# A change to a kernel

A Trainium2 kernel in Tile. Each change is traced through the code before it is run; then its result is given, and at the end why.

## The inputs

From the reference program:

~~~python
D_MODEL = 1024
BATCH = 1
SEQ = 256
DEPTH = 2
MEM_LEN = 256
SSM_WIDTH = D_MODEL // 2
SSM_GROUP = 16
SSM_GROUPS = SSM_WIDTH // SSM_GROUP
SSM_STATE = 64
DIFF_WIDTH = D_MODEL - SSM_WIDTH
DIFF_HEADS = 4
DIFF_V_DIM = DIFF_WIDTH // DIFF_HEADS
DIFF_QK_DIM = DIFF_V_DIM // 2
MIX_WIDTH = SSM_WIDTH + DIFF_WIDTH
IN_PROJ_WIDTH = SSM_WIDTH + 3 * DIFF_WIDTH
XATTN_HEADS = 4
XATTN_HEAD_DIM = D_MODEL // XATTN_HEADS
D_FF = ((8 * D_MODEL // 3 + 127) // 128) * 128
NUM_BUCKETS = 32
MAX_DISTANCE = 128
Q_BLOCK = 128
EPS = 1e-6
kernel_name = "hybrid_s5_diffattn_macaron_decoder"
~~~

The reference program's inputs, by name, type and shape:

~~~text
x: float32 [1, 256, 1024]
mem: float32 [1, 256, 1024]
rel_bias: float32 [32, 4]
ffn1_norm: float32 [2, 1024]
ffn1_w_gate: float32 [2, 1024, 2816]
ffn1_w_up: float32 [2, 1024, 2816]
ffn1_w_down: float32 [2, 2816, 1024]
mix_norm: float32 [2, 1024]
w_in: float32 [2, 1024, 2048]
ssm_lambda_re: float32 [2, 32, 64]
ssm_lambda_im: float32 [2, 32, 64]
ssm_b_re: float32 [2, 32, 64, 16]
ssm_b_im: float32 [2, 32, 64, 16]
ssm_c_re: float32 [2, 32, 16, 64]
ssm_c_im: float32 [2, 32, 16, 64]
ssm_d: float32 [2, 32, 16]
ssm_log_dt: float32 [2, 32]
ssm_w_glu: float32 [2, 512, 1024]
ssm_b_glu: float32 [2, 1024]
ssm_out_norm: float32 [2, 512]
diff_lambda_q1: float32 [2, 64]
diff_lambda_k1: float32 [2, 64]
diff_lambda_q2: float32 [2, 64]
diff_lambda_k2: float32 [2, 64]
diff_subln: float32 [2, 128]
w_out: float32 [2, 1024, 1024]
xattn_norm: float32 [2, 1024]
mem_norm: float32 [2, 1024]
xattn_wq: float32 [2, 1024, 1024]
xattn_wkv: float32 [2, 1024, 2048]
xattn_wo: float32 [2, 1024, 1024]
ffn2_norm: float32 [2, 1024]
ffn2_w_gate: float32 [2, 1024, 2816]
ffn2_w_up: float32 [2, 1024, 2816]
ffn2_w_down: float32 [2, 2816, 1024]
final_norm: float32 [1024]
~~~

## The kernel

This version passes the check below. Parts that the changes do not touch are left out, as marked.

~~~python
import heapq
import math
from contextlib import ExitStack, contextmanager
import numpy as np
import concourse.bass as bass
import concourse.tile as tile
from concourse import mybir
from concourse.masks import make_identity
F32 = mybir.dt.float32
F32R = mybir.dt.float32r
BF16 = mybir.dt.bfloat16
I32 = mybir.dt.int32
AF = mybir.ActivationFunctionType
ALU = mybir.AluOpType
AX = mybir.AxisListType
L = 2
D = 1024
T = 256
DFF = 2816
NCH = DFF // 256
EPS = 1e-6
NGAIN = 45
GOFF = {"ffn1": 0, "mix": 8, "xattn": 16, "mem": 24, "ffn2": 32, "ssm": 40, "sub": 44}
MAGIC = 12582912.0
NUM_BUCKETS = 32
MAX_DISTANCE = 128
NEG = -1.0e30
LAG = 2
N_RAW = 4
N_W = 5
N_S4 = 12
LEAD = 5.0
STEP = 1.28
MARGIN = 0.3
def rel_bucket(n):
    n = np.maximum(n, 0)
    half = NUM_BUCKETS // 2
    nf = np.maximum(n, 1).astype(np.float32)
    large = half + (
        np.log(nf / np.float32(half)) / np.float32(math.log(MAX_DISTANCE / half)) * np.float32(NUM_BUCKETS - half)
    ).astype(np.int32)
    return np.where(n < half, n, np.minimum(large, NUM_BUCKETS - 1))
def host_constants():
    oh = np.zeros((33, 384), np.float32)
    for x in range(383):
        rel = 255 - x
        oh[int(rel_bucket(np.array(rel))) if rel >= 0 else 32, x] = 1.0
    cst = np.zeros((128, 144), np.float32)
    cst[:, 0:64] = np.arange(64, dtype=np.float32)
    cst[:, 65:128] = 1.0
    for e in range(2):
        cst[64 * e:64 * e + 16, 128:144] = np.eye(16, dtype=np.float32)
    return oh, cst
def stream_plan():
    plan = []
    for l in range(L):
        def ffn(nm):
            for j in range(NCH):
                for kp in range(4):
                    plan.append((nm + "_gu", l, 4 * j + kp, "A", (nm, l, 2 * kp), 4 if j == 0 else 1))
                if j >= LAG:
                    for f in range(2):
                        plan.append((nm + "_dn", l, 2 * (j - LAG) + f, "B", None, 1))
            for n in range(2 * (NCH - LAG), 2 * NCH):
                plan.append((nm + "_dn", l, n, "B", None, 2 * LAG))
        def chunk(nm, c, norm, skew):
            for kp in range(4):
                plan.append((nm, l, 4 * c + kp, "A", (norm, l, 2 * kp), skew))
        ffn("ffn1")
        for c in range(4):
            chunk("w_in", c, "mix", 4 if c == 0 else 1)
        for c in range(2):
            chunk("wkv", c, "mem", 1)
        for k in range(4):
            plan.append(("w_glu", l, k, "B", None, 4))
        for k in (4, 5, 6, 7, 0, 1, 2, 3):
            plan.append(("w_out", l, k, "B", ("ssm", l, k) if k < 4 else ("sub", l, 0), 4))
        for c in range(2):
            chunk("wq", c, "xattn", 4 if c == 0 else 1)
        for c in range(2, 4):
            chunk("wkv", c, "mem", 1)
        for k in range(8):
            plan.append(("wo", l, k, "B", None, 4))
        ffn("ffn2")
    need, at, i = [], 0.0, 0
    while i < len(plan):
        n = plan[i][5]
        need += [at + STEP * k for k in range(n)]
        at += 2 * STEP * n
        i += n
    return plan, need
class Task:
    def __init__(self, gen, now):
        self.gen, self.t, self.done, self.waiters = gen, now, False, []
        self.pe = -1.0
class Clock:
    def __init__(self, nc):
        self.nc = nc
        self.now = 0.0
        self.busy = {"act": 0.0, "dve": 0.0, "pool": 0.0}
        self.heap = []
        self.seq = 0
        self.main = Task(None, 0.0)
        self.cur = self.main
        self.table = None
    def spawn(self, gen, at=None):
        t = Task(gen, self.now if at is None else at)
        self.push(t, t.t)
        return t
    def push(self, task, wake):
        self.seq += 1
        heapq.heappush(self.heap, (wake, self.seq, task))
# ... lines 113 to 134 left out
    def aside(self):
        t = self.cur.t
        yield
        self.cur.t = t
    def run_due(self):
        now = self.now
        while self.heap and self.heap[0][0] <= now:
            self.resume(heapq.heappop(self.heap)[2])
    def wait(self, *tasks):
        for task in tasks:
            while not task.done:
                wake, _, x = heapq.heappop(self.heap)
                self.now = max(self.now, wake)
                self.resume(x)
    def step_idle(self):
        wake, _, x = heapq.heappop(self.heap)
        self.now = max(self.now, wake)
        self.resume(x)
    def drain(self):
        while self.heap:
            wake, _, x = heapq.heappop(self.heap)
            self.now = max(self.now, wake)
            self.resume(x)
    def engine(self, e, cost):
        t = self.cur
        start = max(self.busy[e], t.t + 0.13)
        self.busy[e] = start + cost
        t.t = start + cost
    def pe(self, cost):
        t = self.cur
        if t is not self.main and t.t > t.pe:
            self.now = max(self.now, t.t + 0.13)
        self.now += cost
        t.t = t.pe = max(t.t, self.now)
def width(ap):
    n = 1
    for s in ap.shape[1:]:
        n *= s
    return n
class Vector:
    def __init__(self, clock):
        self.c, self.e = clock, clock.nc.vector
    def _run(self, name, n, rate, *a, **k):
        r = getattr(self.e, name)(*a, **k)
        self.c.engine("dve", n * rate + 0.07)
        return r
    def tensor_tensor(self, out, *a, **k):
        return self._run("tensor_tensor", width(out), 1.04e-3, out, *a, **k)
    def scalar_tensor_tensor(self, out, *a, **k):
        return self._run("scalar_tensor_tensor", width(out), 1.04e-3, out, *a, **k)
    def tensor_tensor_scan(self, out, *a, **k):
        return self._run("tensor_tensor_scan", width(out), 1.04e-3, out, *a, **k)
    def tensor_scalar(self, out, *a, **k):
        return self._run("tensor_scalar", width(out), 0.52e-3, out, *a, **k)
    def tensor_copy(self, out, *a, **k):
        return self._run("tensor_copy", width(out), 0.52e-3, out, *a, **k)
    def memset(self, out, *a, **k):
        return self._run("memset", width(out), 0.3e-3, out, *a, **k)
    def reciprocal(self, out, *a, **k):
        return self._run("reciprocal", width(out), 1.04e-3, out, *a, **k)
    def tensor_reduce(self, out, in_, **k):
        return self._run("tensor_reduce", width(in_), 1.04e-3, out, in_, **k)
class Scalar:
    def __init__(self, clock):
        self.c, self.e = clock, clock.nc.scalar
    def activation(self, out, in_, func, **k):
        r = self.e.activation(out, in_, func, **k)
        cost = width(in_) * 0.833e-3 + 0.095 + (0.093 if k.get("accum_out") is not None else 0.0)
        if func not in (AF.Copy, AF.Square) and func != self.c.table:
            self.c.table = func
            cost += 1.28
        self.c.engine("act", cost)
        return r
    def dma_start(self, *a, **k):
        r = self.e.dma_start(*a, **k)
        self.c.engine("act", 0.05)
        self.c.cur.t += 2.2
        return r
class Pool:
    def __init__(self, clock):
        self.c, self.e = clock, clock.nc.gpsimd
    def __getattr__(self, name):
        f = getattr(self.e, name)
        def g(out, *a, **k):
            r = f(out, *a, **k)
            if name == "dma_start":
                self.c.engine("pool", 1.0)
                self.c.cur.t += 2.5
            else:
                self.c.engine("pool", width(out) * 2.2e-3 + 0.2)
            return r
        return g
class Tensor:
    def __init__(self, clock):
        self.c, self.e = clock, clock.nc.tensor
    def matmul(self, out, lhsT, rhs, **k):
        r = self.e.matmul(out, lhsT, rhs, **k)
        n = width(out)
        cost = n / 2400.0 + 0.0025
        if lhsT.dtype == F32:
            cost *= 4
            if lhsT.shape[0] <= 64:
                cost /= 2
        self.c.pe(max(cost, 0.027))
        return r
    def transpose(self, out, in_, ident):
        r = self.e.transpose(out, in_, ident)
        self.c.pe(0.109)
        return r
class Trunk:
    def __init__(self, ctx, tc, io):
        self.tc, self.io = tc, io
        self.c = Clock(tc.nc)
        self.v, self.a, self.g, self.p = Vector(self.c), Scalar(self.c), Pool(self.c), Tensor(self.c)
        P = lambda name, bufs, **kw: ctx.enter_context(tc.tile_pool(name=name, bufs=bufs, **kw))
        self.const = P("const", 1)
        self.xp = P("xp", 2)
        self.rawp = P("raw", N_RAW)
        self.hip = P("hi", N_W)
        self.lop = P("lo", N_W)
        self.tab = P("tab", 1)
        self.s4 = P("s4", N_S4)
        self.zp = P("zp", 4)
        self.gp = P("gp", 2)
        self.tp5 = P("tp5", 3)
        self.jp = P("jp", 1)
        self.sm = P("sm", 4)
        self.sp1 = P("sp1", 1)
        self.acc = P("acc", 2, space=bass.MemoryType.PSUM)
        self.mm = P("mm", 2, space=bass.MemoryType.PSUM)
        self.tp = P("tp", 2, space=bass.MemoryType.PSUM)
        self.dram = P("dram", 1, space=bass.MemoryType.DRAM)
        self.plan, self.need = stream_plan()
        self.main = 0.0
        self.upos = self.nload = self.nsplit = self.nfree = 0
        self.raw, self.w = {}, {}
        self.stream = Task(None, 0.0)
        self.nacc = 0
    def s4t(self, shape, dt=F32, name="s4"):
        return self.s4.tile(shape, dt, tag="s4", name=name)
    def t5t(self, name):
        return self.tp5.tile([128, 512], F32, tag="t5", name=name)
    def small(self, n, name):
        return self.sm.tile([128, n], F32, tag=f"{name}{n}", name=name)
    def tpt(self):
        return self.tp.tile([128, 512], F32, tag="tp", name="tp")
    def mmt(self):
        return self.mm.tile([128, 512], F32, tag="mm", name="mm")
    def acct(self):
        assert self.nacc < 2
        self.nacc += 1
        return self.acc.tile([128, 2, 512], F32, tag="acc", name="acc")
    def acc_done(self):
        self.nacc -= 1
    def acc_wait(self):
        while self.nacc >= 2:
            yield self.c.now + 0.25
    def acc_main(self):
        while self.nacc >= 2:
            self.c.step_idle()
        return self.acct()
    def xt(self):
        return [self.xp.tile([128, 8, 128], F32R, tag=k, name=k) for k in ("xh", "xl")]
    def copy(self, out, in_, scale=1.0):
        self.a.activation(out, in_, AF.Copy, scale=scale)
    def split(self, hi, lo, src):
        self.a.activation(hi, src, AF.Copy)
        self.v.tensor_tensor(lo, src, hi.bitcast(F32), op=ALU.subtract)
    def rstd(self, r, ssq, n, wd):
        self.g.tensor_scalar(r, ssq, 1.0 / wd, EPS, op0=ALU.mult, op1=ALU.add)
        self.g.tensor_tensor(r, r, self.mhalf[:, 0:n], op=ALU.pow)
    def square_sum(self, src, acc):
        j = self.jp.tile([128, 1024], BF16, tag="junk", name="junk")
        self.a.activation(j[:, 0:width(src)], src, AF.Square, accum_out=acc)
    def transpose4(self, src, cols):
        p = self.tpt()
        for i, c in enumerate(cols):
            self.p.transpose(p[:, 128 * i:128 * i + 128], src[:, c:c + 128], self.ident)
        return p
    def fork(self, *gens):
        return [self.c.spawn(g, self.c.cur.t) for g in gens]
    def feed(self, least=-1):
        c = self.c
        prev, c.cur = c.cur, self.stream
        n = len(self.plan)
        while self.nsplit < 2 * n:
            u, q = divmod(self.nsplit, 2)
            if u >= self.nfree + N_W or (u > least and self.need[u] + q * STEP / 2 > self.main + LEAD):
# ... lines 323 to 328 left out
    def load_to(self, m):
        while self.nload < min(m, len(self.plan)):
            r = self.rawp.tile([128, 1024], F32, tag="raw", name="raw")
            src = self.io["wst"][self.nload]
            if self.nload < 2:
                for s in (slice(0, 512), slice(512, 1024)):
                    self.tc.nc.sync.dma_start(r[:, s], src[:, s])
            else:
                self.tc.nc.sync.dma_start(r, src)
            self.raw[self.nload] = r
            self.nload += 1
    def split_unit(self, i, q):
        kind, gain = self.plan[i][3:5]
        if q == 0:
            hi = self.hip.tile([128, 1024], F32R, tag="hi", name="whi")
            lo = self.lop.tile([128, 1024], F32R, tag="lo", name="wlo")
            self.w[i] = [hi, lo, 0.0, 0.0]
        hi, lo = self.w[i][:2]
        s = slice(512 * q, 512 * q + 512)
        r = self.raw[i]
        self.stream.t = 0.0
        if gain is None:
            self.split(hi[:, s], lo[:, s], r[:, s])
        else:
            nm, l, k = gain
            g = l * NGAIN + GOFF[nm] + k + (q if kind == "A" else 0)
            gc = self.gains[:, g:g + 1]
            self.a.activation(hi[:, s], r[:, s], AF.Copy, scale=gc)
            self.v.scalar_tensor_tensor(lo[:, s], r[:, s], gc, hi[:, s].bitcast(F32), op0=ALU.mult, op1=ALU.subtract)
        self.w[i][2 + q] = self.stream.t
        if q == 1:
            del self.raw[i]
    def unit(self, expect):
        i = self.upos
        assert self.plan[i][0] == expect, (i, self.plan[i], expect)
        self.upos += 1
        self.feed(i)
        while self.nsplit < 2 * i + 2:
            self.c.step_idle()
            self.feed(i)
        return self.w.pop(i)
    def free_unit(self):
        self.nfree += 1
    def tick(self, ready):
        self.feed()
        self.c.run_due()
        self.c.now = max(self.c.now, ready + 0.13)
        self.main += STEP / 2
    def mm_a(self, ps, x, w, kt0, first, last):
        xh, xl = x
        wh, wl = w[:2]
        for i in range(2):
            self.tick(w[2 + i])
            s = slice(512 * i, 512 * i + 512)
            k = kt0 + i
            self.p.matmul(ps, xh[:, k, :], wh[:, s], start=first and i == 0, stop=False)
            self.p.matmul(ps, xh[:, k, :], wl[:, s], start=False, stop=False)
            self.p.matmul(ps, xl[:, k, :], wh[:, s], start=False, stop=last and i == 1)
    def mm_b(self, acc, xh, xl, w, first, last):
        wh, wl = w[:2]
        for n in range(2):
            self.tick(w[2 + n])
            s = slice(512 * n, 512 * n + 512)
            for p, (a, b) in enumerate(((xh, wh), (xh, wl), (xl, wh))):
                self.p.matmul(acc[:, n, :], a, b[:, s], start=first and p == 0, stop=last and p == 2)
    def project(self, name, x, evac, preps=None):
        self.c.run_due()
        ps = [self.mmt(), self.mmt()]
        out = []
        if preps is not None:
            us = []
            for t in range(2):
                self.c.wait(preps[t])
                for k in range(4):
                    if t == 0:
                        us.append(self.unit(name))
                    self.mm_a(ps[t], x[t], us[k], 2 * k, k == 0, k == 3)
                    if t == 1:
                        self.free_unit()
                out.append(self.c.spawn(evac(t, ps[t])))
        else:
            for k in range(4):
                u = self.unit(name)
                for t in range(2):
                    self.mm_a(ps[t], x[t], u, 2 * k, k == 0, k == 3)
                    if k == 3:
                        out.append(self.c.spawn(evac(t, ps[t])))
                self.free_unit()
        self.c.run_due()
        return out
    def blocks(self, name, accs, xs, n, first, last, tail=None):
        us = []
        out = []
        for t in range(2):
            for k in range(n):
                if t == 0:
                    us.append(self.unit(name))
                h, l = xs(t, k)
                self.mm_b(accs[t], h, l, us[k], first and k == 0, last and k == n - 1)
                if t == 1:
                    self.free_unit()
            if tail is not None:
                out.append(self.c.spawn(tail(t, accs[t])))
        return out
# ... lines 433 to 451 left out
        self.r[t] = self.small(1, "rstd")
        self.square_sum(h, ssq)
        self.rstd(self.r[t], ssq, 1, D)
        self.rt[t] = self.c.cur.t
        self.c.cur.t = t1
        self.x[t] = x
    def final(self, t, acc, coef):
        h = self.h[t]
        for n in range(2):
            s = slice(512 * n, 512 * n + 512)
            self.v.scalar_tensor_tensor(h[:, s], acc[:, n, :], coef, h[:, s], op0=ALU.mult, op1=ALU.add)
        ssq, r = self.small(1, "ssq"), self.small(1, "rstd")
        self.square_sum(h, ssq)
        self.rstd(r, ssq, 1, D)
        yield
        o = self.s4t([128, 1024], name="fo")
        for n in range(2):
            s = slice(512 * n, 512 * n + 512)
            self.v.scalar_tensor_tensor(o[:, s], h[:, s], r, self.fn[:, s], op0=ALU.mult, op1=ALU.mult)
            self.tc.nc.sync.dma_start(self.io["out"][t * 128:t * 128 + 128, s], o[:, s])
    def ffn(self, nm, preps, tail):
        bank = {}
        gT = {}
        accs = None
        def evac(j):
            def f(t, ps):
                c = self.c
                c.cur.t = max(c.cur.t, self.rt[t])
                sg = self.gp.tile([128, 256], F32, tag="sg", name="sg")
                g = self.gp.tile([128, 256], F32, tag="g", name="g")
                self.a.activation(sg, ps[:, 0:256], AF.Silu, scale=self.r[t])
                self.v.scalar_tensor_tensor(g, ps[:, 256:512], self.r[t], sg, op0=ALU.mult, op1=ALU.mult)
                yield
                if j not in bank:
                    bank[j] = self.tpt()
                    n = 0
                else:
                    n = 1
                p = bank[j]
                for f in range(2):
                    o = f * 256 + t * 128
                    self.p.transpose(p[:, o:o + 128], g[:, f * 128:f * 128 + 128], self.ident)
                if n == 1:
                    hl = self.s4t([128, 2, 512], F32R, name="gT")
                    self.split(hl[:, 0, :], hl[:, 1, :], p)
                    gT[j] = hl
            return f
        def xs(j, f, t):
            o = f * 256 + t * 128
            return gT[j][:, 0, o:o + 128], gT[j][:, 1, o:o + 128]
        tasks = {}
        for j in range(NCH):
            tasks[j] = self.project(nm + "_gu", self.x, evac(j), preps if j == 0 else None)
            if j >= LAG:
                i = j - LAG
                self.c.wait(*tasks.pop(i))
                if accs is None:
                    accs = [self.acc_main(), self.acc_main()]
                for f in range(2):
                    u = self.unit(nm + "_dn")
                    for t in range(2):
                        self.mm_b(accs[t], *xs(i, f, t), u, i == 0 and f == 0, False)
                    self.free_unit()
        for i in range(NCH - LAG, NCH):
            self.c.wait(*tasks.pop(i))
        base = NCH - LAG
        return self.blocks(nm + "_dn", accs, lambda t, k: xs(base + k // 2, k % 2, t), 2 * LAG, False, True, tail)
    def exp_acc(self, out, x, n):
        v = self.v
        k, r, q = (self.sp1.tile([128, n], F32, tag=f"e{i}{n}", name="ex") for i in "krq")
        e = self.sp1.tile([128, n], I32, tag=f"ei{n}", name="ei")
        v.tensor_scalar(r, x, -87.0, 88.0, op0=ALU.max, op1=ALU.min)
        v.tensor_scalar(k, r, 1.4426950408889634, MAGIC, op0=ALU.mult, op1=ALU.add)
        yield
        v.tensor_scalar(k, k, -MAGIC, None, op0=ALU.add)
        v.scalar_tensor_tensor(r, k, -0.693359375, r, op0=ALU.mult, op1=ALU.add)
        yield
        v.scalar_tensor_tensor(r, k, 2.12194440e-4, r, op0=ALU.mult, op1=ALU.add)
        v.tensor_scalar(q, r, 1.0 / 5040.0, None, op0=ALU.mult)
        for c in (1.0 / 720.0, 1.0 / 120.0, 1.0 / 24.0, 1.0 / 6.0, 0.5, 1.0):
            v.scalar_tensor_tensor(q, q, c, r, op0=ALU.add, op1=ALU.mult)
            yield
        v.tensor_scalar(k, k, 127.0, 0.0, op0=ALU.add, op1=ALU.max)
        v.tensor_scalar(e, k, 8388608.0, None, op0=ALU.mult)
        yield
        v.scalar_tensor_tensor(out, q, 1.0, e.bitcast(F32), op0=ALU.add, op1=ALU.mult)
    def round_(self, out, x):
        self.v.tensor_scalar(out, x, MAGIC, None, op0=ALU.add)
        yield
        self.v.tensor_scalar(out, out, -MAGIC, None, op0=ALU.add)
        yield
    def ssm_tables(self, l, tb):
        v, a, g, io = self.v, self.a, self.g, self.io
        t16 = lambda nm: self.sp1.tile([128, 16], F32, tag="p_" + nm, name=nm)
        def cmul(ore, oim, ar, ai, br, bi, t1, t2):
            v.tensor_tensor(ore, ar, br, op=ALU.mult)
            v.tensor_tensor(oim, ar, bi, op=ALU.mult)
            yield
            v.tensor_tensor(t1, ai, bi, op=ALU.mult)
            v.tensor_tensor(t2, ai, br, op=ALU.mult)
            yield
            v.tensor_tensor(ore, ore, t1, op=ALU.subtract)
            v.tensor_tensor(oim, oim, t2, op=ALU.add)
            yield
        p = self.sp1.tile([128, 3, 16], F32, tag="sp", name="sp")
# ... lines 557 to 562 left out
        dc = self.sp1.tile([128, 16], F32, tag="dc", name="dc")
# ... lines 564 to 583 left out
        yield from self.round_(n, fr)
        v.tensor_tensor(fr, fr, n, op=ALU.subtract)
        cs, sn = t16("cs"), t16("sn")
        v.scalar_tensor_tensor(x1, th, -1.0, th, op0=ALU.mult, op1=ALU.max)
# ... lines 588 to 592 left out
        cs_t = self.tab.tile([128, 2, 1024], F32, tag="tC", name="rot")
        d_t = self.tab.tile([128, 2, 1024], F32, tag="tD", name="dt")
# ... lines 595 to 606 left out
        yield from self.round_(rn, an)
        v.tensor_tensor(an, an, rn, op=ALU.subtract)
        yield
        v.scalar_tensor_tensor(rn, an, -1.0, an, op0=ALU.mult, op1=ALU.max)
        yield
        a.activation(sn, th, AF.Sin)
        a.activation(cs, x1, AF.Sin, bias=self.halfpi, scale=-1.0)
        a.activation(cs_t[:, 1, :], an, AF.Sin, scale=6.283185)
        a.activation(cs_t[:, 0, :], rn, AF.Sin, bias=self.halfpi, scale=-6.283185)
        yield
        pw = self.sp1.tile([128, 2, 16, 5], F32, tag="pw", name="pw")
# ... lines 618 to 625 left out
        pr = self.sp1.tile([128, 2, 16, 4], F32, tag="pr", name="pr")
# ... lines 627 to 629 left out
        f = self.sp1.tile([128, 2, 16], F32, tag="fz", name="fz")
# ... lines 631 to 644 left out
        yield
        v.tensor_tensor(f[:, 1, :], f[:, 1, :], y1, op=ALU.subtract)
        v.tensor_tensor(f[:, 0, :], f[:, 0, :], x1, op=ALU.mult)
        v.tensor_tensor(f[:, 1, :], f[:, 1, :], x1, op=ALU.mult)
# ... lines 649 to 651 left out
        yield from cmul(bb[:, 0, 0], bb[:, 0, 1], gf(f[:, 0, :]), gf(f[:, 1, :]), b[:, 0, 0], b[:, 0, 1], bb[:, 1, 0], bb[:, 1, 1])
        vv = [self.s4t([128, 16, 4, 16], name="V") for _ in range(2)]
        tmp = [self.s4t([128, 16, 4, 16], name="Vt") for _ in range(2)]
        pj = lambda r: pr[:, r].unsqueeze(3).to_broadcast([128, 16, 4, 16])
        bh = lambda r: bb[:, 0, r].unsqueeze(2).to_broadcast([128, 16, 4, 16])
        yield from cmul(vv[0], vv[1], pj(0), pj(1), bh(0), bh(1), *tmp)
        vt = self.tab.tile([128, 16, 2, 64], F32, tag="tA", name="VT")
        tb["vt"] = vt
        for q in range(4):
            ps = self.tpt()
            for i in range(8):
                m, ri = 4 * q + i // 2, i % 2
                for e in range(2):
                    s = slice(64 * e, 64 * e + 64)
                    self.p.matmul(ps[s, 64 * i:64 * i + 64], vv[ri][s, m].rearrange("p j h -> p (j h)"),
                                  self.ident[s, s], start=True, stop=True)
            self.copy(vt[:, 4 * q:4 * q + 4].rearrange("p m r x -> p (m r x)"), ps)
            yield
        w = self.tab.tile([128, 2, 16, 5, 16], F32, tag="tB", name="W")
# ... lines 671 to 673 left out
        for k in range(5):
# ... lines 675 to 681 left out
            yield
            v.tensor_tensor(wr, wr, tmp[:, 0], op=ALU.subtract)
            v.scalar_tensor_tensor(wi, wi, -1.0, tmp[:, 1], op0=ALU.mult, op1=ALU.subtract)
            yield
        ks = self.s4t([128, 16, 4, 16], name="ks")
        for q in range(2):
# ... lines 688 to 696 left out
            for e in range(2):
                s = slice(64 * e, 64 * e + 16)
                self.copy(ks[s, 8 * q:8 * q + 8].rearrange("p m j h -> p (m j h)"), ps[s, :])
            yield
        dd = self.s4t([128, 16, 16], name="dd")
        for e in range(2):
            s = slice(64 * e, 64 * e + 16)
            v.tensor_tensor(dd[s], dc[s].unsqueeze(2).to_broadcast([16, 16, 16]),
                            self.cst[s, 128:144].unsqueeze(1).to_broadcast([16, 16, 16]), op=ALU.mult)
            v.tensor_tensor(ks[s, :, 0, :], ks[s, :, 0, :], dd[s], op=ALU.add)
            yield
        tt = d_t[:, 1, :].rearrange("p (m i h) -> p m i h", m=16, i=4)
        for e in range(2):
            for j in range(4):
                r0 = 64 * e + 16 * j
                g.dma_start(tt[r0:r0 + 16, :, j:4, :], ks[64 * e:64 * e + 16, :, 0:4 - j, :])
            yield
    def mixer(self, l, preps, tb, tables, tail):
        v, c = self.v, self.c
        vt = w = cs = dtt = None
        qk = []
        vz = [None, None]
        st = {}
        mx = [None, None]
        def z_copy(ps, t):
            c.cur.t = max(c.cur.t, self.rt[t])
            z = self.zp.tile([128, 512], F32, tag="z", name="z")
            self.copy(z, ps, scale=self.r[t])
            return z
        def ssm_evac(t, ps):
            if t == 0:
                st["uq"] = self.s4t([128, 4, 256], name="uq")
            z = z_copy(ps, t)
            for gh in range(2):
                r0 = gh * 64 + t * 32
                self.a.dma_start(st["uq"][r0:r0 + 32], z[:, gh * 256:gh * 256 + 256])
            return
            yield
        def qk_evac(i):
            def f(t, ps):
                if t == 0:
                    qk.append(self.s4t([128, 4, 256], name="qkT"))
                z = z_copy(ps, t)
                yield
                p = self.transpose4(z, [0, 128, 256, 384])
                self.copy(qk[i][:, :, t * 128:t * 128 + 128], p.rearrange("p (a b) -> p a b", a=4))
            return f
        def v_evac(t, ps):
            vz[t] = z_copy(ps, t)
            return
            yield
        def ssm_states(z_tasks):
            yield z_tasks[0]
            yield z_tasks[1]
            for x in tables:
                yield x
            vt, w, cs, dtt = tb["vt"], tb["w"], tb["cs"], tb["dtt"]
            uq = st["uq"]
            up = self.s4t([128, 16, 4, 16], name="up")
            self.copy(up.rearrange("p g j h -> p j g h"), uq.rearrange("p j (g h) -> p j g h", h=16))
            yield
            upf = up.rearrange("p g j h -> p (g j h)")
            u_t = st["u"] = self.s4t([128, 1024], name="U")
            for b in range(2):
                p = self.transpose4(upf, [512 * b + 128 * k for k in range(4)])
                self.copy(u_t[:, 512 * b:512 * b + 512], p)
            yield
            yield from self.acc_wait()
            RI = [self.acct(), self.acct()]
            for ri in range(2):
                for gh in range(2):
                    yield c.now + 0.01
                    for pp in range(8):
                        m = 8 * gh + pp
                        for e in range(2):
                            s = slice(64 * e, 64 * e + 64)
                            self.p.matmul(RI[ri][s, gh, 64 * pp:64 * pp + 64], vt[s, m, ri, :],
                                          u_t[s, 128 * pp + 64 * gh:128 * pp + 64 * gh + 64], start=True, stop=True)
            yield
            R, I = (x.rearrange("p a b -> p (a b)") for x in RI)
# ... lines 777 to 790 left out
            yield
            tt(p3, p3, p2, ALU.subtract)
            yield
            y_r, y_i = p2, self.s4t([128, 1024], name="p")
# ... lines 795 to 800 left out
            v.memset(xr[:, 0:1], 0.0)
            s1 = slice(1, 1024)
            tt(xr[:, s1], y_r[:, s1], C[:, 0:n], ALU.mult)
            yield
            tt(p3[:, s1], y_i[:, s1], S[:, 0:n], ALU.mult)
            yield
            tt(xr[:, s1], xr[:, s1], p3[:, s1], ALU.subtract)
            yield
            tt(y_r[:, s1], y_r[:, s1], S[:, 0:n], ALU.mult)
            yield
            tt(y_i[:, s1], y_i[:, s1], C[:, 0:n], ALU.mult)
            yield
            tt(xi[:, s1], y_r[:, s1], y_i[:, s1], ALU.add)
            st["x"] = (xr, xi)
        def ssm_out(states):
            yield states
            w, dtt = tb["w"], tb["dtt"]
            u_t = st["u"]
# ... lines 819 to 844 left out
            for pb in range(2):
                p = self.transpose4(ygf, [256 * i + 128 * pb for i in range(4)])
                pv = p.rearrange("p (i g c) -> p i g c", i=4, g=2)
                o = [x.rearrange("p (g b) (c i) -> p b i g c", b=2, i=4)[:, pb] for x in yt]
                self.split(o[0], o[1], pv)
        def attn(t, deps, vdeps):
            for d in deps:
                yield d
            qT, kT = qk
            W = 128 * (t + 1)
            aT = self.s4t([128, 4, 2, 128], name="aT")
            b0 = 128 * (1 - t)
            for hp in range(2):
# ... lines 858 to 887 left out
                for hh in range(2):
                    for kb in range(t + 1):
                        o = (hh * (t + 1) + kb) * 128
                        self.p.transpose(p[:, o:o + 128], sb[:, 0, hh, kb * 128:kb * 128 + 128], self.ident)
                self.copy(aT[:, 2 * hp:2 * hp + 2, 0:t + 1, :],
                          p[:, 0:256 * (t + 1)].rearrange("p (a b c) -> p a b c", a=2, b=t + 1))
            yield
            while len(vdeps) < 2:
                yield c.now + 0.5
            for d in vdeps:
                yield d
            o = self.tpt()
            for h in range(4):
                for kb in range(t + 1):
                    self.p.matmul(o[:, h * 128:h * 128 + 128], aT[:, h, kb, :], vz[kb][:, h * 128:h * 128 + 128],
                                  start=kb == 0, stop=kb == t)
            on, sq = self.t5t("on"), self.t5t("sq")
            self.copy(on, o)
            self.a.activation(sq, on, AF.Square)
            ssq, r = self.small(4, "ssq"), self.small(4, "rstd")
            yield
            v.tensor_reduce(ssq, sq.rearrange("p (a b) -> p a b", a=4), axis=AX.X, op=ALU.add)
            self.rstd(r, ssq, 4, 128)
            yield
            o4 = on.rearrange("p (a b) -> p a b", a=4)
            v.tensor_tensor(o4, o4, r.unsqueeze(2).to_broadcast([128, 4, 128]), op=ALU.mult)
            yield
            if mx[t] is None:
                mx[t] = self.xt()
            p = self.transpose4(on, [0, 128, 256, 384])
            o = [b[:, 4:8, :].rearrange("p a b -> p (a b)") for b in mx[t]]
            self.split(o[0], o[1], p)
        def key_evac(ch, after):
            def f(t, ps):
                if ch == 1:
                    for x in after:
                        yield x
                z = self.zp.tile([128, 512], F32, tag="z", name="z")
                self.copy(z, ps, scale=self.rmem[t])
                yield
                for x in after:
                    yield x
                if t == 0:
                    if ch == 0:
                        k = self.tab.tile([128, 2, 4, 256], F32R, tag="tA", name="kTm")
                        self.kT.append([k[:, 0], k[:, 1]])
                    else:
                        self.kT.append([self.s4t([128, 4, 256], F32R, name="kTm") for _ in range(2)])
                p = self.transpose4(z, [0, 128, 256, 384])
                o = [x[:, :, t * 128:t * 128 + 128] for x in self.kT[ch]]
                self.split(o[0], o[1], p.rearrange("p (a b) -> p a b", a=4))
            return f
        def glu_out(t, acc):
            if t == 0:
                st["bg"] = self.s4t([128, 1024], name="bglu")
                with c.aside():
                    self.g.dma_start(st["bg"], self.io["b_glu"][l:l + 1, :].to_broadcast([128, 1024]))
            bg = st["bg"]
            gt, vl = self.t5t("gt"), self.t5t("vl")
            v.tensor_tensor(gt, acc[:, 1, :], bg[:, 512:1024], op=ALU.add)
            v.tensor_tensor(vl, acc[:, 0, :], bg[:, 0:512], op=ALU.add)
            self.acc_done()
            self.a.activation(gt, gt, AF.Sigmoid)
            yield
            v.tensor_tensor(vl, vl, gt, op=ALU.mult)
            ssq, r = self.small(1, "ssq"), self.small(1, "rstd")
            self.square_sum(vl, ssq)
            self.rstd(r, ssq, 1, 512)
            yield
            v.tensor_scalar(vl, vl, r, None, op0=ALU.mult)
            yield
            p = self.transpose4(vl, [0, 128, 256, 384])
            o = [b[:, 0:4, :].rearrange("p a b -> p (a b)") for b in mx[t]]
            self.split(o[0], o[1], p)
        self.kT = []
        zt = self.project("w_in", self.x, ssm_evac, preps)
        states = c.spawn(ssm_states(zt))
        qt = self.project("w_in", self.x, qk_evac(0))
        kt = self.project("w_in", self.x, qk_evac(1))
        vk = []
        at = [c.spawn(attn(t, qt + kt, vk)) for t in range(2)]
        vk += self.project("w_in", self.x, v_evac)
        ys = c.spawn(ssm_out(states))
        ktm = self.project("wkv", self.mx, key_evac(0, [states]))
        ktm = ktm + self.project("wkv", self.mx, key_evac(1, ktm))
        self.ktasks = ktm
        c.wait(ys, *at)
        accs = [self.acc_main(), self.acc_main()]
        yt = st["y"]
        go = self.blocks("w_glu", accs, lambda t, k: (yt[0][:, k, t * 128:t * 128 + 128], yt[1][:, k, t * 128:t * 128 + 128]),
                         4, True, True, glu_out)
        c.run_due()
        accs = [self.acc_main(), self.acc_main()]
        self.blocks("w_out", accs, lambda t, k: (mx[t][0][:, 4 + k, :], mx[t][1][:, 4 + k, :]), 4, True, False)
        c.wait(*go)
        return self.blocks("w_out", accs, lambda t, k: (mx[t][0][:, k, :], mx[t][1][:, k, :]), 4, False, True, tail)
    def cross(self, l, preps, tail):
        v, c = self.v, self.c
        q = [self.tab.tile([128, 8, 256], F32R, tag=k, name="qTc") for k in ("tC", "tD")]
        def q_evac(ch):
            def f(t, ps):
                c.cur.t = max(c.cur.t, self.rt[t])
                z = self.zp.tile([128, 512], F32, tag="z", name="z")
                self.copy(z, ps, scale=self.r[t])
                yield
                p = self.transpose4(z, [0, 128, 256, 384])
                o = [x[:, 4 * ch:4 * ch + 4, t * 128:t * 128 + 128] for x in q]
                self.split(o[0], o[1], p.rearrange("p (a b) -> p a b", a=4))
            return f
        pT = [None, None]
        half = {}
        def scores(t, ch, dep):
            yield dep
            for d in self.ktasks:
                yield d
            if ch == 0:
                yield from self.acc_wait()
                half[t] = self.acct()
            s = half[t][:, ch, :].rearrange("p (a b) -> p a b", a=2)
            for hh in range(2):
                for kb in range(2):
                    qs = [x[:, 4 * ch + 2 * hh + kb, t * 128:t * 128 + 128] for x in q]
                    ks = [x[:, 2 * hh + kb, :] for x in self.kT[ch]]
                    for i, (x, y) in enumerate(((0, 0), (0, 1), (1, 0))):
                        self.p.matmul(s[:, hh, :], qs[x], ks[y], start=kb == 0 and i == 0, stop=kb == 1 and i == 2)
            yield
            nm, sm = self.small(2, "nm"), self.small(2, "sums")
            v.tensor_reduce(nm, s, axis=AX.X, op=ALU.max, negate=True)
            v.tensor_scalar(nm, nm, 0.0625, None, op0=ALU.mult)
            yield
            pb = self.t5t("prob")
            for hh in range(2):
                self.a.activation(pb[:, 256 * hh:256 * hh + 256], s[:, hh, :], AF.Exp, bias=nm[:, hh:hh + 1], scale=0.0625,
                                  accum_out=sm[:, hh:hh + 1])
            if ch == 1:
                self.acc_done()
            yield
            v.reciprocal(sm, sm)
            for hh in range(2):
                v.tensor_scalar(pb[:, 256 * hh:256 * hh + 256], pb[:, 256 * hh:256 * hh + 256], sm[:, hh:hh + 1], None, op0=ALU.mult)
            yield
            if pT[ch] is None:
                pT[ch] = [self.s4t([128, 4, 256], F32R, name="pT") for _ in range(2)]
            tp = self.transpose4(pb, [0, 128, 256, 384])
            o = [x[:, :, t * 128:t * 128 + 128] for x in pT[ch]]
            self.split(o[0], o[1], tp.rearrange("p (a b) -> p a b", a=4))
        q0 = self.project("wq", self.x, q_evac(0), preps)
        s0 = [c.spawn(scores(t, 0, q0[t])) for t in range(2)]
        q1 = self.project("wq", self.x, q_evac(1))
        s1 = [c.spawn(scores(t, 1, q1[t])) for t in range(2)]
        vv = [None, None]
        def v_evac(ch):
            def f(t, ps):
                if t == 0:
                    vv[ch] = self.tab.tile([128, 2, 2, 512], F32R, tag=("tB", "tA")[ch], name="vc")
                hi, lo = vv[ch][:, 0, t, :], vv[ch][:, 1, t, :]
                self.copy(hi, ps, scale=self.rmem[t])
                v.scalar_tensor_tensor(lo, ps, self.rmem[t], hi.bitcast(F32), op0=ALU.mult, op1=ALU.subtract)
                return
                yield
            return f
        ox = [None, None]
        def o_evac(ch, o):
            if ch == 0:
                ox[0], ox[1] = self.xt(), self.xt()
            ov = o.rearrange("p a (b q) -> p (a b) q", b=2)
            for t in range(2):
                dst = [x[:, 4 * ch:4 * ch + 4, :] for x in ox[t]]
                self.split(dst[0], dst[1], ov[:, :, t * 128:t * 128 + 128])
            self.acc_done()
            return
            yield
        def pv(ch, deps):
            c.wait(*deps)
            o = self.acc_main()
            for hh in range(2):
                for b in range(2):
                    col = 256 * hh + 128 * b
                    for kb in range(2):
                        vs = [vv[ch][:, x, kb, col:col + 128] for x in range(2)]
                        ps = [x[:, 2 * hh + kb, :] for x in pT[ch]]
                        for i, (x, y) in enumerate(((0, 0), (0, 1), (1, 0))):
                            self.p.matmul(o[:, hh, 256 * b:256 * b + 256], vs[x], ps[y], start=kb == 0 and i == 0,
                                          stop=kb == 1 and i == 2)
                c.run_due()
            return c.spawn(o_evac(ch, o))
        v0 = self.project("wkv", self.mx, v_evac(0))
        c.wait(*s1)
        e0 = pv(0, s0 + v0)
        v1 = self.project("wkv", self.mx, v_evac(1))
        e1 = pv(1, s1 + v1)
        c.wait(e0)
        accs = [self.acc_main(), None]
        us = []
        xs = lambda t, k: (ox[t][0][:, k, :], ox[t][1][:, k, :])
        for t in range(2):
            if t == 1:
                c.wait(e1)
                accs[1] = self.acc_main()
            for k in range(4):
                if t == 0:
                    us.append(self.unit("wo"))
                self.mm_b(accs[t], *xs(t, k), us[k], k == 0, False)
                if t == 1:
                    self.free_unit()
        return self.blocks("wo", accs, lambda t, k: xs(t, 4 + k), 4, False, True, tail)
    def setup(self):
        nc, io, c = self.tc.nc, self.io, self.const
        g = self.g
        self.gains = c.tile([128, L * NGAIN], F32, name="gains")
        self.h = [c.tile([128, 1024], F32, name=f"h{t}") for t in range(2)]
        nc.scalar.dma_start(self.gains, io["gains"])
        for s in (slice(0, 512), slice(512, 1024)):
            nc.sync.dma_start(self.h[0][:, s], io["x"][0:128, s])
        self.load_to(1)
        nc.sync.dma_start(self.h[1], io["x"][128:256, :])
        self.load_to(N_RAW)
        self.ident = c.tile([128, 128], F32, name="ident")
        make_identity(nc, self.ident)
        self.mhalf = c.tile([128, 4], F32, name="mhalf")
        g.memset(self.mhalf, -0.5)
        self.halfpi = c.tile([128, 1], F32, name="halfpi")
        g.memset(self.halfpi, math.pi / 2)
        self.cst = c.tile([128, 144], F32, name="cst")
        self.nlam = c.tile([128, L], F32, name="nlam")
        self.bias = c.tile([128, 4, 256], F32, name="bias")
        self.x = [None, None]
        self.r = [None, None]
        self.rt = [0.0, 0.0]
        self.mx = [None, None]
        self.rmem = [None, None]
        g.dma_start(self.cst, io["cst"])
        for l in range(L):
# ... lines 1121 to 1123 left out
    def setup_bias(self):
        g, io = self.g, self.io
        tbl = self.sp1.tile([33, 4], F32, tag="tbl", name="tbl")
# ... lines 1127 to 1130 left out
        scr = self.dram.tile([128, 4, 384], F32, name="scr")
# ... lines 1132 to 1142 left out
    def setup_lam(self):
# ... lines 1144 to 1153 left out
        for l in range(L):
            o = self.nlam[:, l:l + 1]
            v.tensor_tensor(o, e[:, 2 * l + 1:2 * l + 2], e[:, 2 * l:2 * l + 1], op=ALU.subtract)
            v.tensor_scalar(o, o, -(0.8 - 0.6 * math.exp(-0.3 * l)), None, op0=ALU.add)
    def setup_mem(self, t):
        m = self.s4t([128, 1024], name="mem")
        self.g.dma_start(m, self.io["mem"][t * 128:t * 128 + 128, :])
        yield
        ssq = self.const.tile([128, 1], F32, name=f"ssqm{t}")
        r = self.rmem[t] = self.const.tile([128, 1], F32, name=f"rmem{t}")
# ... lines 1164 to 1166 left out
        x = self.mx[t] = [self.const.tile([128, 8, 128], F32R, name=f"mem{k}{t}") for k in range(2)]
# ... lines 1168 to 1172 left out
    def setup_rest(self):
        yield from self.setup_mem(0)
        yield from self.setup_mem(1)
        yield from self.setup_bias()
        yield from self.setup_lam()
    def chain(self, *gens):
        for x in gens:
            yield from x
    def run(self):
# ... lines 1182 to 1187 left out
        for l in range(L):
# ... lines 1189 to 1197 left out
            preps = self.ffn("ffn2", preps, prep(0.5) if l < L - 1 else (lambda t, acc: self.final(t, acc, 0.5)))
        c.wait(*preps)
        c.drain()
        assert self.upos == len(self.plan) == self.nfree
def trace(tc, io):
    with ExitStack() as ctx:
        k = Trunk(ctx, tc, io)
        with tc.manual_schedule():
            k.run()
def lay_out(a):
    f = {k: np.asarray(v) for k, v in a.items()}
    def type_a(w):
        n = w.shape[1] // 512
        return w.reshape(4, 2, 128, n, 512).transpose(3, 0, 2, 1, 4).reshape(n * 4, 128, 1024)
    def type_b(w):
        return w.reshape(-1, 128, 1024)
    groups = {}
    for l in range(L):
# ... lines 1216 to 1220 left out
        groups["w_in", l] = type_a(f["w_in"][l])
        groups["wkv", l] = type_a(f["xattn_wkv"][l])
        groups["wq", l] = type_a(f["xattn_wq"][l])
        groups["wo", l] = type_b(f["xattn_wo"][l])
# ... lines 1225 to 1240 left out
    oh, cst = host_constants()
    out = dict(x=f["x"].reshape(T, D), mem=f["mem"].reshape(T, D), wst=wst, gains=gains, s5p=s5p, s5b=s5b, s5c=s5c, s5d=s5d,
               lq=lq, rel_bias=f["rel_bias"], b_glu=f["ssm_b_glu"], final_norm=f["final_norm"].reshape(1, D), oh=oh, cst=cst)
    return {k: np.ascontiguousarray(v) for k, v in out.items()}
def kernel(**inputs):
# ... lines 1246 to 1249 left out
    for name, a in lay_out(inputs).items():
        arrays[f"in_{name}"] = a
        io[name] = nc.dram_tensor(f"in_{name}", a.shape, mybir.dt.from_np(a.dtype), kind="ExternalInput").ap()
    io["out"] = nc.dram_tensor("out_h", (T, D), F32, kind="ExternalOutput").ap()
# ... lines 1254 to 1258 left out
~~~

## The check

Each version is built for the chip and then run in the instruction-level simulator with its race detector on. The run must end, and the outputs must be finite and agree with the reference within bounds. A version can fail by a data race, a semaphore race, a deadlock, NaN or inf, wrong values, a read of memory that it has not written, or a refusal by the build. The simulator fills memory that was never written with NaN and refuses most reads of bytes that still belong to an earlier tile. Tile gives a tile its slot at its first write; tiles of one tag take their slots in the order in which the code first writes them, while other ready work may be reordered; a deadlock over slots is found when the kernel is built.

## Change 1, to the kernel above

~~~diff
--- before.py
+++ after.py
@@ -69,7 +69,7 @@
         ffn("ffn1")
         for c in range(4):
             chunk("w_in", c, "mix", 4 if c == 0 else 1)
-        for c in range(2):
+        for c in range(3):
             chunk("wkv", c, "mem", 1)
         for k in range(4):
             plan.append(("w_glu", l, k, "B", None, 4))
@@ -77,8 +77,7 @@
             plan.append(("w_out", l, k, "B", ("ssm", l, k) if k < 4 else ("sub", l, 0), 4))
         for c in range(2):
             chunk("wq", c, "xattn", 4 if c == 0 else 1)
-        for c in range(2, 4):
-            chunk("wkv", c, "mem", 1)
+        chunk("wkv", 3, "mem", 1)
         for k in range(8):
             plan.append(("wo", l, k, "B", None, 4))
         ffn("ffn2")
@@ -269,7 +268,7 @@
         self.upos = self.nload = self.nsplit = self.nfree = 0
         self.raw, self.w = {}, {}
         self.stream = Task(None, 0.0)
-        self.nacc = 0
+        self.nacc = self.nmm = 0
     def s4t(self, shape, dt=F32, name="s4"):
         return self.s4.tile(shape, dt, tag="s4", name=name)
     def t5t(self, name):
@@ -279,6 +278,9 @@
     def tpt(self):
         return self.tp.tile([128, 512], F32, tag="tp", name="tp")
     def mmt(self):
+        while self.nmm >= 2:
+            self.c.step_idle()
+        self.nmm += 1
         return self.mm.tile([128, 512], F32, tag="mm", name="mm")
     def acct(self):
         assert self.nacc < 2
@@ -286,6 +288,8 @@
         return self.acc.tile([128, 2, 512], F32, tag="acc", name="acc")
     def acc_done(self):
         self.nacc -= 1
+    def mm_done(self):
+        self.nmm -= 1
     def acc_wait(self):
         while self.nacc >= 2:
             yield self.c.now + 0.25
@@ -476,11 +480,14 @@
         def evac(j):
             def f(t, ps):
                 c = self.c
+                if j:
+                    yield tasks[j - 1][t]
                 c.cur.t = max(c.cur.t, self.rt[t])
                 sg = self.gp.tile([128, 256], F32, tag="sg", name="sg")
                 g = self.gp.tile([128, 256], F32, tag="g", name="g")
                 self.a.activation(sg, ps[:, 0:256], AF.Silu, scale=self.r[t])
                 self.v.scalar_tensor_tensor(g, ps[:, 256:512], self.r[t], sg, op0=ALU.mult, op1=ALU.mult)
+                self.mm_done()
                 yield
                 if j not in bank:
                     bank[j] = self.tpt()
@@ -504,7 +511,7 @@
             tasks[j] = self.project(nm + "_gu", self.x, evac(j), preps if j == 0 else None)
             if j >= LAG:
                 i = j - LAG
-                self.c.wait(*tasks.pop(i))
+                self.c.wait(*tasks[i])
                 if accs is None:
                     accs = [self.acc_main(), self.acc_main()]
                 for f in range(2):
@@ -513,7 +520,7 @@
                         self.mm_b(accs[t], *xs(i, f, t), u, i == 0 and f == 0, False)
                     self.free_unit()
         for i in range(NCH - LAG, NCH):
-            self.c.wait(*tasks.pop(i))
+            self.c.wait(*tasks[i])
         base = NCH - LAG
         return self.blocks(nm + "_dn", accs, lambda t, k: xs(base + k // 2, k % 2, t), 2 * LAG, False, True, tail)
     def exp_acc(self, out, x, n):
@@ -722,6 +729,7 @@
             c.cur.t = max(c.cur.t, self.rt[t])
             z = self.zp.tile([128, 512], F32, tag="z", name="z")
             self.copy(z, ps, scale=self.r[t])
+            self.mm_done()
             return z
         def ssm_evac(t, ps):
             if t == 0:
@@ -734,6 +742,8 @@
             yield
         def qk_evac(i):
             def f(t, ps):
+                if i:
+                    yield qt[t]
                 if t == 0:
                     qk.append(self.s4t([128, 4, 256], name="qkT"))
                 z = z_copy(ps, t)
@@ -742,9 +752,8 @@
                 self.copy(qk[i][:, :, t * 128:t * 128 + 128], p.rearrange("p (a b) -> p a b", a=4))
             return f
         def v_evac(t, ps):
+            yield kt[t]
             vz[t] = z_copy(ps, t)
-            return
-            yield
         def ssm_states(z_tasks):
             yield z_tasks[0]
             yield z_tasks[1]
@@ -924,6 +933,7 @@
                         yield x
                 z = self.zp.tile([128, 512], F32, tag="z", name="z")
                 self.copy(z, ps, scale=self.rmem[t])
+                self.mm_done()
                 yield
                 for x in after:
                     yield x
@@ -971,6 +981,8 @@
         ktm = self.project("wkv", self.mx, key_evac(0, [states]))
         ktm = ktm + self.project("wkv", self.mx, key_evac(1, ktm))
         self.ktasks = ktm
+        self.vv = [None, None]
+        self.vtasks = self.project("wkv", self.mx, self.val_evac(0, "tC", [states]))
         c.wait(ys, *at)
         accs = [self.acc_main(), self.acc_main()]
         yt = st["y"]
@@ -981,14 +993,26 @@
         self.blocks("w_out", accs, lambda t, k: (mx[t][0][:, 4 + k, :], mx[t][1][:, 4 + k, :]), 4, True, False)
         c.wait(*go)
         return self.blocks("w_out", accs, lambda t, k: (mx[t][0][:, k, :], mx[t][1][:, k, :]), 4, False, True, tail)
+    def val_evac(self, ch, tag, after):
+        def f(t, ps):
+            for x in after:
+                yield x
+            if t == 0:
+                self.vv[ch] = self.tab.tile([128, 2, 2, 512], F32R, tag=tag, name="vc")
+            hi, lo = self.vv[ch][:, 0, t, :], self.vv[ch][:, 1, t, :]
+            self.copy(hi, ps, scale=self.rmem[t])
+            self.v.scalar_tensor_tensor(lo, ps, self.rmem[t], hi.bitcast(F32), op0=ALU.mult, op1=ALU.subtract)
+            self.mm_done()
+        return f
     def cross(self, l, preps, tail):
         v, c = self.v, self.c
-        q = [self.tab.tile([128, 8, 256], F32R, tag=k, name="qTc") for k in ("tC", "tD")]
+        q = [self.tab.tile([128, 8, 256], F32R, tag=k, name="qTc") for k in ("tB", "tD")]
         def q_evac(ch):
             def f(t, ps):
                 c.cur.t = max(c.cur.t, self.rt[t])
                 z = self.zp.tile([128, 512], F32, tag="z", name="z")
                 self.copy(z, ps, scale=self.r[t])
+                self.mm_done()
                 yield
                 p = self.transpose4(z, [0, 128, 256, 384])
                 o = [x[:, 4 * ch:4 * ch + 4, t * 128:t * 128 + 128] for x in q]
@@ -1035,17 +1059,7 @@
         s0 = [c.spawn(scores(t, 0, q0[t])) for t in range(2)]
         q1 = self.project("wq", self.x, q_evac(1))
         s1 = [c.spawn(scores(t, 1, q1[t])) for t in range(2)]
-        vv = [None, None]
-        def v_evac(ch):
-            def f(t, ps):
-                if t == 0:
-                    vv[ch] = self.tab.tile([128, 2, 2, 512], F32R, tag=("tB", "tA")[ch], name="vc")
-                hi, lo = vv[ch][:, 0, t, :], vv[ch][:, 1, t, :]
-                self.copy(hi, ps, scale=self.rmem[t])
-                v.scalar_tensor_tensor(lo, ps, self.rmem[t], hi.bitcast(F32), op0=ALU.mult, op1=ALU.subtract)
-                return
-                yield
-            return f
+        vv = self.vv
         ox = [None, None]
         def o_evac(ch, o):
             if ch == 0:
@@ -1071,10 +1085,8 @@
                                           stop=kb == 1 and i == 2)
                 c.run_due()
             return c.spawn(o_evac(ch, o))
-        v0 = self.project("wkv", self.mx, v_evac(0))
-        c.wait(*s1)
-        e0 = pv(0, s0 + v0)
-        v1 = self.project("wkv", self.mx, v_evac(1))
+        v1 = self.project("wkv", self.mx, self.val_evac(1, "tA", s0))
+        e0 = pv(0, s0 + s1 + self.vtasks)
         e1 = pv(1, s1 + v1)
         c.wait(e0)
         accs = [self.acc_main(), None]
~~~

### Trace

1. Hunks in order.
 - `stream_plan`: three `wkv` chunks (0, 1, 2) come before `w_glu`, and chunk 3 after `wq`.
 - `Trunk`: new counter `nmm`. `mmt` steps the clock while `nmm >= 2`, and `mm_done` is added (PSUM tag `mm`, 2 slots).
 - ffn `evac`: waits for `tasks[j - 1][t]` and calls `mm_done`; `tasks.pop` becomes `tasks[i]`.
 - Mixer: `z_copy` and `key_evac` call `mm_done`; `qk_evac(1)` waits for `qt[t]`; `v_evac` waits for `kt[t]`. A third `wkv` project with `val_evac(0, "tC", [states])` is added.
 - New method `val_evac`, writing tab tag `tC` or `tA`.
 - Cross: `q` moves from tC/tD to tB/tD and `q_evac` calls `mm_done`. The local `v_evac` and the separate `c.wait(*s1)` go, and chunk 3 is projected before `pv(0)`.

2. Stream order. Does `assert self.plan[i][0] == expect` hold, with the right columns? The mixer takes w_in x4 chunks, wkv x3, w_glu 4, w_out 8. Cross takes wq x2, wkv x1, wo 8. The plan gives w_in 4, wkv 0, 1, 2, w_glu, w_out, wq 0, 1, wkv 3, wo. `vv[0]` previously took chunk 2 and `vv[1]` chunk 3, and the same holds now. The packing of `wst` is in left-out lines of `lay_out`, but plan entries still carry `4 * c + kp`. The total unit count is unchanged, so the final assertion on `upos` and `nfree` balances.

3. `need` loop: `chunk("wkv", 3, "mem", 1)` adds four entries with n=1, each advancing i by 1. The preceding wq chunk 0 is exactly four entries with n=4. The groups stay aligned.

4. Balance of `nmm`. Each `project` adds 2. Decrements, one per t:
 - ffn `evac`: after the `g` operation.
 - `ssm_evac`, `qk_evac`, `v_evac`: inside `z_copy`.
 - `key_evac`: after the copy.
 - `val_evac`: after the lo operation.
 - `q_evac`: after the copy.
 First trip: nmm goes 0, 1, 2 with no wait. Second project: the first `mmt` waits for one decrement and the second for the other, so both earlier evacuations have been emitted before either new tile is written. That is a stricter order than the two slots need. No printed `mmt` call lies outside `project`. Some `ps` allocations in `ssm_tables`, `attn` and `ssm_out` are left out, so a hidden caller cannot be excluded, and none is assumed.

5. Can `step_idle` run on an empty heap, or main wait on something only main can supply?
 - ffn j=1: `evac(0)` has no task wait, so it runs. At j=2, `evac(1)` waits for `tasks[0][t]`, already spawned and needing only `tpt` and `s4t`. At j=10, `tasks[9]` still exists.
 - `tasks[j - 1]` is assigned when `project` returns, before project j begins, so the closure finds it.
 - qt: `qk_evac(0)` is free. kt: its evac waits for `qt[t]`, assigned by then. v: its evac waits for `kt[t]`, assigned before that project.
 - attn polls `while len(vdeps) < 2`. It keeps the heap populated but blocks nobody main needs: the `mmt` calls of the v project wait only on kt copies.

6. Mixer, the longest chain. The `key_evac(0)` copy is immediate and frees both. The `key_evac(1)` copy waits for the first key tasks, which wait for `states`. `val_evac(0)`'s project therefore blocks main in `mmt` until `states` ends. Does `states` need main? It waits for the z tasks, the tables and `acc_wait`. Both z tasks follow `self.c.wait(preps[t])`, so the ffn accumulators are past their tails, and main takes no acc tile until after `c.wait(ys, *at)`. The `prep` body, where `acc_done` should sit, is left out, but its ordering is unchanged. `states` can finish without main.

7. Tag tC. `cs_t` is first, then `vc` of chunk 2. Is `rot` still to be read when `val_evac(0)` is emitted? Its `C` and `S` reads appear in `ssm_states`, the last being `tt(y_i[:, s1], y_i[:, s1], C[:, 0:n], ALU.mult)`, before `st["x"]`. `ssm_out` fetches only `w, dtt = tb["w"], tb["dtt"]`. `val_evac` yields on `states` before its first write, so every printed reader precedes it.

8. Tags tB and tD. `q[0]` now replaces W and `q[1]` still replaces `d_t`. Both are read by `ssm_out`. The first write is in `q_evac`, after the mixer's `c.wait(ys, *at)`, so the last readers are already emitted. Sizes: W is 2*16*5*16*4 = 10240 bytes against q's 8192. tC: cs is 8192 and vc 2*2*512*4 = 8192. No growth.

9. Tag tA. VT, then `kTm`, then `vc` of chunk 3. `kT[0]` is read by scores with ch 0. `val_evac(1, "tA", s0)` yields on both s0 tasks before allocating. VT's reads end in `ssm_states`, and `key_evac(0)` waits for that. The chain closes in emission order.

10. Could t=1 of `val_evac` run before t=0 and find `self.vv[ch]` as None? Both wait on the same list, and t=0 is spawned first and with an earlier or equal time. `resume` is left out. `key_evac(0)` relies on the same ordered wake-up, and `(wake, seq)` in the heap breaks ties by push order. For `qk_evac(1)` the waits differ: `qt[0]` against `qt[1]`. Both do a ScalarE copy, `busy["act"]` makes the second later, then each resumes for its transposes; `qt[0]` finishes first.

11. The removed wait. `c.wait(*s1)` stood before `pv(0)`. Now `pv(0, s0 + s1 + self.vtasks)` waits for the same tasks, so `pT[0]` and `vv[0]` are complete before the matmuls. `pv(1)` waits for `s1 + v1`, completing `pT[1]` and `vv[1]`. During the v1 project, `val_evac(1)` holds both mm tiles until s0 ends. s0 needs `ktasks`, q0 and acc tiles, none held by the mm waiters. No cycle results.

12. Accumulators in cross. `half[0]` and `half[1]` bring nacc to 2, and the ch 1 scores bring it to 0 before `pv(0)`. `pv(0)` gives 1, `pv(1)` 2, and `c.wait(e0)` 1. `accs[0]` makes 2, then `c.wait(e1)` and `accs[1]` make 2 again. The assertion in `acct` holds.

13. Small pools. `gp` has two slots per tag: `evac(j)` for t now starts only after `evac(j-1)` for t is done, so at most two `g` tiles are live. For `tp`, bank[j+1] may open while bank[j] awaits t=1, two banks at most from the ffn; fewer can be open than without the chain. In `zp`, the two `vz` plus two key tiles fill four slots, and the key-1 copies wait for the first key tasks, which free two. `val_evac` uses no z tile. The `s4` allocations have the same number and owners; only their timing relative to main moves.

14. Operands and PSUM. `val_evac` does a ScalarE copy from PSUM to SBUF, then a VectorE operation with one PSUM tensor, a [128,1] scalar and one SBUF tensor. By the Trainium skill, VectorE may take one tensor input from PSUM, so this is legal. The VectorE operation reads `hi`, so it follows the ScalarE read and the two do not meet in the bank. `self.rmem` and `self.mx` persist in `const`.

15. Layer 1. `self.vv` is reset in the mixer after layer 0's cross has emitted both `pv` calls. Where the next tables are spawned is left out in `run`. tB and tA already held V tiles until `pv` in the earlier code; tC now takes tB's place, ending at `pv(0)`, no later than tA's end.

16. Weighing. No printed line yields a cycle, a stale tile or a wrong chunk. The riskiest new access is the write of `vc` into tC during the mixer, and it is closed by `for x in after: yield x` with `[states]`, together with `ssm_out` taking only `w` and `dtt`. What remains is slot timing in `s4` and `zp` and the left-out bodies, where a slot deadlock would be the likeliest failure. The forecast is that the version passes.

Verdict before the run: it passes the check (chance of passing: 77 in 100).

### Result

The version passed the check.

## Why change 1 passed

A near version deadlocked:

~~~text
DeadlockException: Deadlock detected!
Tile mm_2941 (needed by I-2943, InstMatmult from kernel.py::230) is waiting for a slot of tag 'mm' (without tag= or offset=, a tile's tag is its name) of pool 'mm' (bufs=2); all of that tag's slots are held by mm_2814, mm_2815.
Tile raw_3001 (needed by I-3002, InstDMACopy from kernel.py::336) is waiting for a slot of tag 'raw' (without tag= or offset=, a tile's tag is its name) of pool 'raw' (bufs=4); all of that tag's slots are held by raw_2875, raw_2899, raw_2926, raw_2955.
If the tiles on a line above must be live at the same time, raise bufs= for their tag or give some of them another tag.
  line 1253, in kernel: with tile.TileContext(nc) as tc:
~~~

From that version to this one (the hunks that bear on the fault; 7 others are left out):

~~~diff
--- before.py
+++ after.py
@@ -269,5 +269,5 @@
         self.raw, self.w = {}, {}
         self.stream = Task(None, 0.0)
-        self.nacc = 0
+        self.nacc = self.nmm = 0
     def s4t(self, shape, dt=F32, name="s4"):
         return self.s4.tile(shape, dt, tag="s4", name=name)
@@ -279,4 +279,7 @@
         return self.tp.tile([128, 512], F32, tag="tp", name="tp")
     def mmt(self):
+        while self.nmm >= 2:
+            self.c.step_idle()
+        self.nmm += 1
         return self.mm.tile([128, 512], F32, tag="mm", name="mm")
     def acct(self):
@@ -286,4 +289,6 @@
     def acc_done(self):
         self.nacc -= 1
+    def mm_done(self):
+        self.nmm -= 1
     def acc_wait(self):
         while self.nacc >= 2:
@@ -722,4 +730,5 @@
             z = self.zp.tile([128, 512], F32, tag="z", name="z")
             self.copy(z, ps, scale=self.r[t])
+            self.mm_done()
             return z
         def ssm_evac(t, ps):
@@ -924,4 +934,5 @@
                 z = self.zp.tile([128, 512], F32, tag="z", name="z")
                 self.copy(z, ps, scale=self.rmem[t])
+                self.mm_done()
                 yield
                 for x in after:
@@ -992,4 +1003,5 @@
             self.copy(hi, ps, scale=self.rmem[t])
             self.v.scalar_tensor_tensor(lo, ps, self.rmem[t], hi.bitcast(F32), op0=ALU.mult, op1=ALU.subtract)
+            self.mm_done()
         return f
     def cross(self, l, preps, tail):
~~~

The place most likely to break is the two-slot tag `mm`. Change 1 puts a third `wkv` project directly after `key_evac(1, ktm)`, whose evacuation yields on the first key tasks and through them on `states`, before its copy reads `ps`. Main would then emit matmuls into new `mm` tiles while the copies that free the old ones are not yet emitted. The first key tasks' transposes, emitted once `states` ends, would follow on the same PE stream, behind the matmul that waits: a cycle.

`while self.nmm >= 2: self.c.step_idle()` prevents this. Main emits no new pair until each earlier `ps` has had its last read emitted and `mm_done()` called.

The near version has neither counter nor calls. Its message shows that state: `mm_2941`, needed by `InstMatmult` I-2943, waits while `mm_2814` and `mm_2815` hold both slots. The `raw` line is likely a consequence, the weight stream backing up behind it. The message does not name the project; the key chunk 1 pair as holders is likely.

In the original kernel that project was the mixer's last, and `c.wait(ys, *at)` plus the accumulation blocks came before the next `mmt`. The deciding rule, emission order against slots, comes from the code and the message.

On a chip. No chip run of this version is shown, and a pass in the simulator leaves that open.

The trace in hindsight. The forecast was right. Steps 4 to 6 decided it: main blocks in `mmt` until `states` ends, and `states` needs nothing from main. Step 4's "a stricter order than the two slots need" does not say that the order is what prevents a deadlock: without it the near version deadlocked. Step 3 passes over wq chunk 1, which stands directly before `wkv` chunk 3 and has four entries with n=1; alignment holds anyway. Step 12's "`pv(1)` 2" gives one path only, since `pv` waits on its tasks and calls `run_due`, either of which may run `e0` first; the 1 after `c.wait(e0)` holds on either path. Step 16 ranked tC riskiest and left `mm` out. Steps 2, 6, 10 and 15 lean on left-out `lay_out`, `prep`, `resume` and `run`. The pass settles the open doubts over `s4` and `zp` slots for this build.

To carry over. When a project is added behind one whose evacuation waits on other tasks before reading its PSUM tile, check that the reads freeing the slots are emitted before the new matmuls, and that the tasks they await need nothing from the blocked emitter.
